# A change to a kernel

A Trainium2 kernel in raw Bass. Each change is traced through the code before it is run; then its result is given, and at the end why.

## The inputs

From the reference program:

~~~python
D_MODEL = 1024
BATCH = 1
SEQ = 256
DEPTH = 2
MOBA_HEAD_DIM = 128
MOBA_HEADS = D_MODEL // (2 * MOBA_HEAD_DIM)
MOBA_BLOCK = 256
MOBA_TOPK = 3
MOBA_QBLOCK = 32
GLA_DV = 128
GLA_HEADS = D_MODEL // (2 * GLA_DV)
GLA_DK = GLA_DV // 2
GLA_GATE_RANK = 16
GLA_GATE_NORM = 16.0
GLA_CHUNK = 64
GDN_DK = 128
GDN_DV = 128
GDN_HEADS = D_MODEL // GDN_DV
GDN_CONV = 4
GDN_CHUNK = 64
RPE_BUCKETS = 32
RPE_MAX_DIST = 2048
N_EXPERTS = 64
TOP_K = 6
N_GROUPS = 8
TOPK_GROUPS = 4
D_EXPERT = 256
D_SHARED = 256
ROUTED_SCALE = 2.5
MOE_BLOCK = 128
DEEPNORM_ALPHA = float((2 * DEPTH) ** 0.25)
DEEPNORM_BETA = float((8 * DEPTH) ** -0.25)
LN_EPS = 1e-5
NORM_EPS = 1e-6
N_EVEN = (DEPTH + 1) // 2
N_ODD = DEPTH // 2
MOBA_W = MOBA_HEADS * MOBA_HEAD_DIM
GLA_QK_W = GLA_HEADS * GLA_DK
GLA_V_W = GLA_HEADS * GLA_DV
EVEN_SPLITS = (MOBA_W, MOBA_W, MOBA_W, GLA_QK_W, GLA_QK_W, GLA_V_W, GLA_V_W, GLA_GATE_RANK)
EVEN_IN = sum(EVEN_SPLITS)
EVEN_MIX = MOBA_W + GLA_V_W
GRID_W = 64
def setup_inputs(seed=0):
    out = dict(first_inputs(seed))
    for name, value in second_inputs(seed + 1).items():
        if name != "x":
            out[name + "_2"] = value
    return out
def setup_inputs(seed=0):
    import zlib
    import numpy as np
    out = dict(_drawn_inputs(seed))
    spreads = {}
    factors = {'rpe_bias': 4.466,
     'ev_gk_w2': 4.68,
     'ev_gk_b': 8.0,
     'ev_norm': 8.0,
     'od_a_log': 3.877,
     'od_dt_bias': 3.18,
     'od_norm': 21.715,
     'ctx_2': 5.701,
     'b_mod_2': 5.454,
     'pool_scale_2': 5.573,
     'q_norm_g_2': 8.0,
     'k_norm_g_2': 8.0,
     'hy_conv_b_2': 8.0,
     'hy_b1_2': 8.0,
     'hy_b2_2': 5.433,
     'hy_freq_2': 8.0}
    for name, (base, spread) in spreads.items():
        noise = np.random.default_rng([zlib.crc32(name.encode()), seed]).standard_normal(out[name].shape)
        drawn = base * np.exp(spread * noise) if base else spread * noise
        out[name] = jnp.asarray(drawn.astype(out[name].dtype))
    for name, factor in factors.items():
        out[name] = (out[name] * factor).astype(out[name].dtype)
    return out
~~~

## The kernel

This version passes the check below. Parts that the changes do not touch are left out, as marked.

~~~python
import math
from contextlib import ExitStack
import numpy as np
import concourse.bass as bass
from concourse import mybir
F32 = mybir.dt.float32
ACT = mybir.ActivationFunctionType
ALU = mybir.AluOpType
AX = mybir.AxisListType
D = 1024
T = 256
NE = 64
ALPHA = float(4 ** 0.25)
STOP = None
CAP = 64
R0, R1 = 3, 1
def shape_constants():
    p = np.arange(128)
    blk = {}
    blk["ident"] = np.eye(128)
    blk["flip"] = np.eye(128)[::-1]
    blk["ones"] = np.ones((128, 128))
    same = (p[:, None] // 64) == (p[None, :] // 64)
    blk["incl"] = (same & (p[:, None] <= p[None, :])).astype(float)
    blk["after"] = (same & (p[:, None] > p[None, :])).astype(float)
    blk["same"] = same.astype(float)
    blk["before"] = (p[:, None] < p[None, :]).astype(float)
    blk["pick"] = (p[:, None] % 32 == np.arange(2)[None, :]).astype(float)
    blk["iota"] = np.broadcast_to(np.arange(64), (128, 64))
    lv = []
    for b in (1, 2, 4, 8, 16, 32):
        pair = (p[:, None] // (2 * b)) == (p[None, :] // (2 * b))
        lv.append(pair & (p[:, None] % (2 * b) >= b) & (p[None, :] % (2 * b) < b))
    blk["level"] = np.stack(lv, 1).reshape(128, -1).astype(float)
    rot = np.zeros((128, 128))
# ... lines 36 to 82 left out
    rs = np.ones((128, 512))
    rs[:, ::64] = 0.0
    blk["rset"] = rs
    eps = np.zeros((128, 4))
# ... lines 87 to 99 left out
class Queue:
    def __init__(self, sem):
        self.sem, self.n, self.ops, self.seen = sem, 0, [], {}
    def wait(self, *toks):
        for t in toks:
            if t is None:
                continue
            if isinstance(t, list):
                self.wait(*t)
                continue
            s, v = t
            if self.seen.get(s.name, 0) < v:
                self.seen[s.name] = v
                self.ops.append(lambda e, s=s, v=v: e.wait_ge(s, v))
    def do(self, fn, *toks, inc=True):
        self.wait(*toks)
        if not inc:
            self.ops.append(fn)
            return None
        self.n += 1
        self.ops.append(lambda e, s=self.sem: fn(e).then_inc(s, 1))
        return (self.sem, self.n)
    def last(self):
        return (self.sem, self.n)
    def enter(self, sem):
        self.kept = (self.sem, self.n, self.ops, dict(self.seen))
        self.sem, self.n, self.ops = sem, 0, []
    def leave(self, flag):
        body = self.ops
        self.sem, self.n, self.ops, self.seen = self.kept
        self.ops.append((flag, body))
    def emit(self, e):
        for n, op in enumerate(self.ops):
            if isinstance(op, tuple):
                flag, body = op
                reg = e.alloc_register(f"flag{n}_{self.sem.name}")
                e.reg_load(reg, flag)
                with e.If_ne(reg, 0):
                    for o in body:
                        o(e)
            else:
                op(e)
class Ring:
    def __init__(self, ids):
        self.ids, self.at = list(ids), 0
        self.free = {i: [] for i in ids}
    def take(self):
        i = self.ids[self.at % len(self.ids)]
        self.at += 1
        return i, self.free[i]
    def rel(self, i, *toks):
        self.free[i] = list(toks)
def build(nc, A, out, at, lo):
    ctx = ExitStack()
    with ctx:
        def sb(name, shape, dt=F32):
            return ctx.enter_context(nc.sbuf_tensor(name, shape, dt))
        def sem(name):
            return ctx.enter_context(nc.semaphore(name))
        pe, act, dve, pool, sp = (Queue(sem("s_" + n)) for n in ("pe", "act", "dve", "pool", "sp"))
        dcount = {}
        def dma(q, dst, src, s, *toks):
            dcount[s.name] = dcount.get(s.name, 0) + 16
            q.wait(*toks)
            q.ops.append(lambda e: e.dma_start(dst, src).then_inc(s, 16))
            return (s, dcount[s.name])
        NS = 6
# ... lines 167 to 171 left out
        xT = sb("xT", [128, 8, T])
        hT = sb("hT", [128, 8, T])
        slab = sb("slab", [128, 9, 2048])
        ps = [ctx.enter_context(nc.psum_tensor(f"ps{i}", [128, 512], F32)) for i in range(8)]
        pr = Ring(range(8))
        def C(name):
            c0, n = at[name]
            return cst[:, c0:c0 + n]
        ident, flip, ones = C("ident"), C("flip"), C("ones")
        eps5, eps6 = C("eps")[:, 0:1], C("eps")[:, 1:2]
        one_c = C("eps")[:, 2:3]
        def S(i, *dims):
            v = slab[:, i, :]
            if len(dims) == 1:
                return v[:, 0:dims[0]]
            if len(dims) == 2:
                return v[:, 0:dims[0] * dims[1]].rearrange("p (a b) -> p a b", b=dims[1])
            return v[:, 0:dims[0] * dims[1] * dims[2]].rearrange("p (a b c) -> p a b c", b=dims[1], c=dims[2])
        def bc(v, n):
            return v.unsqueeze(1).broadcast_to([v.shape[0], n, v.shape[1]])
        def inner(v, n):
            return v.unsqueeze(2).broadcast_to([v.shape[0], v.shape[1], n])
        def mm(o, lhsT, rhs, start, stop, *toks, inc=False, skip=False):
            return pe.do(lambda e: e.matmul(o, lhsT, rhs, start=start, stop=stop, skip_group_check=skip),
                         *toks, inc=inc)
        def tr(o, i, *toks, inc=False):
            n = i.shape[0]
            return pe.do(lambda e: e.transpose(o, i, ident[0:n, 0:n]), *toks, inc=inc)
        def afn(o, i, fn, *toks, scale=1.0, bias=0.0, acc=None):
            return act.do(lambda e: e.activation(o, i, fn, bias=bias, scale=scale, accum_out=acc), *toks)
        def tt(q, o, a, b, op, *toks):
            return q.do(lambda e: e.tensor_tensor(o, a, b, op), *toks)
        def ts(q, o, a, s1, s2, op0, op1, *toks):
            if s2 is None:
                return q.do(lambda e: e.tensor_scalar(o, a, s1, None, op0), *toks)
            return q.do(lambda e: e.tensor_scalar(o, a, s1, s2, op0, op1), *toks)
        def stt(o, a, s, b, op0, op1, *toks):
            return dve.do(lambda e: e.scalar_tensor_tensor(o, a, s, b, op0, op1), *toks)
        def copy(o, i, *toks):
            return dve.do(lambda e: e.tensor_copy(o, i), *toks)
        fill_rate = [0]
        def meet():
            all_ = [q.last() for q in (pe, act, dve, pool)]
            fill(fill_rate[0])
            for q in (pe, act, dve, pool):
                q.wait(*all_)
            return all_
        class Unit:
            pass
        def unit(src, a, b):
            u = Unit()
            u.i, free = wr.take()
            u.v = wplace(u.i)[:, 0:a * b].rearrange("p (a b) -> p a b", b=b)
            u.tok = dma(sp, u.v, src, (wsec[-1] if wsec else wsem)[u.i], *free)
            return u
        def wplace(i):
            return wbuf[:, i, :] if i < NS else (slab[:, 7, :], slab[:, 8, :],
                                                 wP[:, :, :].rearrange("p a b -> p (a b)"))[i - NS]
        def pair_unit(g, u_, k0):
            u = Unit()
            u.i, free = wr.take()
            u.v = wplace(u.i).rearrange("p (k n) -> p k n", n=512)
            for half, w in ((0, g), (1, u_)):
                u.tok = dma(sp, u.v[:, :, half * 256:half * 256 + 256],
                            w.rearrange("(p k) n -> p k n", k=8)[:, k0:k0 + 4, :], wsem[u.i], *free)
            return u
        def cols(w, c0, n):
            return unit(w.rearrange("(p k) n -> p k n", k=8)[:, :, c0:c0 + n], 8, n)
        def rows(w, k0):
            return unit(w.rearrange("(k p) n -> p k n", p=128)[:, k0:k0 + 2, :], 2, w.shape[1])
        def proj_f(w, c0, n, rhs, evac, *ready):
            u = cols(w, c0, n)
            b, free = pr.take()
            pe.wait(u.tok, free, *ready)
            for m in range((n + 127) // 128):
                mc = min(128, n - m * 128)
                for k in range(8):
                    t = mm(ps[b][0:mc, m * 256:(m + 1) * 256], u.v[:, k, m * 128:m * 128 + mc], rhs[:, k, :],
                           k == 0, k == 7, inc=(k == 7))
            wr.rel(u.i, t)
            pr.rel(b, evac(ps[b], t))
        def proj_t(w, c0, n, lhs, evac, *ready):
            u = cols(w, c0, n)
            b, free = pr.take()
            pe.wait(u.tok, free, *ready)
            for m in range(2):
                for k in range(8):
                    t = mm(ps[b][:, m * 256:m * 256 + n], lhs[:, k, m * 128:(m + 1) * 128], u.v[:, k, :],
                           k == 0, k == 7, inc=(k == 7))
            wr.rel(u.i, t)
            pr.rel(b, evac(ps[b], t))
        YB = (4, 5, 6, 7)
        def Y(j):
            return ps[YB[j // 2]][:, (j % 2) * 256:(j % 2) * 256 + 256]
        def down(u, rhs, first, last, *ready):
            pe.wait(u.tok, *ready)
            t = None
            for kk in range(2):
                for j in range(8):
                    fin = kk == 1 and j == 7
                    t = mm(Y(j), u.v[:, kk, j::8], rhs[kk], first and kk == 0 and j % 2 == 0,
                           last and kk == 1 and j % 2 == 1, inc=fin, skip=True)
            wr.rel(u.i, t)
            return t
        def take_y():
            toks = []
            for b in YB:
                toks += pr.free[b]
            pr.ids, pr.at = [0, 1, 2, 3], 0
            return toks
        def give_y(tok):
            for b in YB:
                pr.rel(b, tok)
            pr.ids, pr.at = list(range(8)), 0
# ... lines 286 to 297 left out
        vec = sb("vec", [128, 21, 8])
        small = {}
        def vload(i, src, n=1):
            if n == 1:
                return dma(pool, vec[:, i, :], src.rearrange("(p k) -> p k", k=8), s_sm)
            return dma(pool, vec[:, i:i + n, :], src.rearrange("s (p k) -> p s k", k=8), s_sm)
# ... lines 304 to 320 left out
        def srow(name, src):
            n = src.shape[0]
            place[name] = row[0]
            dma(pool, stage[row[0]:row[0] + n, 1, :], src, s_sm)
            row[0] += n
# ... lines 326 to 352 left out
        t_sm = dma(pool, adt[:, 1, :], A["od_dt_bias"].broadcast_to([128, 8]), s_sm)
        def vc(i, j):
            return vec[:, i, j:j + 1]
        def cv1(name, j=0):
            r = place[name] + j
            return colv[:, 1, r:r + 1]
        pe.wait(t_in, t_sm)
        b, free = pr.take()
        tr(ps[b][:, 0:96], stage[0:96, 0, :])
# ... lines 362 to 366 left out
        pr.rel(b, t_cols)
        def to_features(src, dst, tok):
            last = None
            for k2 in range(4):
                b, free = pr.take()
                pe.wait(free, tok)
                for kk in range(2):
                    for m in range(2):
# ... lines 375 to 385 left out
        mods = sb("mods", [128, 18, 8])
# ... lines 387 to 391 left out
        m_done = {}
        def half_section(w, s, half, base, ctx_too=False):
            def first():
                wv = w.rearrange("(p k) n -> p k n", k=8)
# ... lines 396 to 399 left out
                for q in range(2):
                    pe.wait(us[q].tok)
                    for i in range(4):
                        t = mm(ps[b][32 * i:32 * i + 32, :], cz[:, 0 if base < 12 else 1, 4 * q + i, :],
# ... lines 404 to 427 left out
        for l in range(2):
            for s_ in range(6):
                for hf in range(2):
                    tasks.append(half_section(A["ada_w"][l], s_, hf, 6 * l))
        for l in range(2):
            for s_ in range(3):
                for hf in range(2):
                    tasks.append(half_section(A["w_mod_2"][l], s_, hf, 12 + 3 * l, l == 0 and s_ < 2))
        t_left = [len(tasks)]
        def fill(n):
            for _ in range(n):
                if tasks:
                    f, g = tasks.pop(0)
                    later.append((g, f()))
                if len(later) > 1 or (later and not tasks):
                    g, x = later.pop(0)
                    g(*x)
        def fill_to(n):
            while len(tasks) > n:
                fill(1)
            while later:
                g, x = later.pop(0)
                g(*x)
            return dve.last()
        def mc(base, s, j):
            return mods[:, base + s, j:j + 1]
        def scale_shift(dst, src, g, bcol, *toks):
            for j in range(8):
                t = ts(dve, dst[:, j, :], src[:, j, :], g(j), bcol(j), ALU.mult, ALU.add, *toks)
            return t
        def col_sum(src, n, scale_tok, *toks):
            b, free = pr.take()
            pe.wait(free, *toks)
            for k in range(n):
                t = mm(ps[b][:, 0:256], ones, src[:, k, :], k == 0, k == n - 1, inc=(k == n - 1))
            return b, t
        rs_t = sb("rs_t", [128, 2, 512])
        eps_a = {1e-5: eps5, 1e-6: eps6}
        def rsqrt(o, tmp, src, scale, eps, *toks):
            t = afn(tmp, src, ACT.Ln, *toks, scale=scale, bias=eps_a[eps])
            return afn(o, tmp, ACT.Exp, t, scale=-0.5)
        def norm_to(dst, src, sq, eps, tok, mean=True):
            rs = rs_t[:, 0, 0:256]
            if mean:
                b, t = col_sum(src, 8, None, tok)
                t = ts(dve, rs_t[:, 1, 256:512], ps[b][:, 0:256], 1.0 / D, None, ALU.mult, None, t)
                pr.rel(b, t)
                tok = tt(dve, src, src, bc(rs_t[:, 1, 256:512], 8), ALU.subtract, t)
            t = afn(sq, src, ACT.Square, tok)
            b, t = col_sum(sq, 8, None, t)
            t = rsqrt(rs, rs_t[:, 1, 0:256], ps[b][:, 0:256], 1.0 / D, eps, t)
            pr.rel(b, t)
            return tt(dve, dst, src, bc(rs, 8), ALU.mult, t, tok)
        def residual(base, gsec, t_y, vi, l, hbase, hsec):
            u, sq = S(8, 8, 256), S(7, 8, 256)
            meet()
            t = ts(dve, u, xT[:, :, :], ALPHA, None, ALU.mult, None)
            for j in range(8):
                t = stt(u[:, j, :], Y(j), mc(base, gsec, j), u[:, j, :], ALU.mult, ALU.add, t_y, t)
            give_y(t)
            t = norm_to(u, u, sq, 1e-5, t)
            t = scale_shift(xT, u, lambda j: vc(vi + l, j), lambda j: vc(vi + 2 + l, j), t)
            if hbase is not None:
                t = scale_shift(hT, xT, lambda j: mc(hbase, hsec + 1, j), lambda j: mc(hbase, hsec, j), t)
            return t
        def out_proj(w, src, *ready):
            toks = take_y()
            for q in range(4):
                u = rows(w, 2 * q)
                t = down(u, [src[:, 2 * q, :], src[:, 2 * q + 1, :]], q == 0, q == 3, toks, *ready)
            return t
        rtS = sb("rtS", [128, 2, 66])
        rtG = sb("rtG", [128, 2, 12])
        rt8 = sb("rt8", [128, 2, 8, 8])
        rtm = S(6, 768).rearrange("p (a m e) -> p a m e", a=6, m=2)
        wT = rs_t[0:64, 0, 0:256]
        wov = rtm[:, 5, :, :]
        hid = S(0, 8, 256).rearrange("p (h m) n -> p h m n", m=2)
        hsg = S(1, 2, 256)
        flags = sb("flags", [1, 2], mybir.dt.int32)
        t_sent = pool.do(lambda e: e.memset(rtS[:, :, :], -2e38))
        t_sent = pool.do(lambda e: e.memset(rtG[:, :, :], -2e38), t_sent)
        def route(l, t_h):
            b, free = pr.take()
            u = cols(A["moe_router_w"][l], 0, 64)
            pe.wait(free, t_h, u.tok)
            for m in range(2):
                for k in range(8):
# ... lines 516 to 518 left out
            lg = ps[b][:, 0:128].rearrange("p (m e) -> p m e", m=2)
            sc, sel, gm, wk = rtm[:, 0, :, :], rtm[:, 1, :, :], rtm[:, 2, :, 0:8], rtm[:, 3, :, :]
            t = afn(sc, lg, ACT.Exp, t, scale=-1.0)
            pr.rel(b, t)
            t = ts(dve, sc, sc, 1.0, None, ALU.add, None, t)
            t = dve.do(lambda e: e.reciprocal(sc, sc), t)
            t = tt(dve, sel, sc, bc(rtb[:, l, :], 2), ALU.add, t)
            for m in range(2):
                for g in range(8):
# ... lines 528 to 584 left out
        def moe_rest(l):
# ... lines 586 to 610 left out
            for e in range(NE + 1):
                if e < NE:
# ... lines 613 to 621 left out
                    for m in range(2):
                        b, free = gu.take()
                        pe.wait(ug.tok, uu.tok, free)
                        for half, u in ((0, ug), (1, uu)):
                            for k in range(8):
# ... lines 627 to 649 left out
        def moe(l, t_h):
# ... lines 651 to 667 left out
            for m in range(2):
                b, free = pr.take()
                pe.wait(ug.tok, uu.tok, free)
                for half, u in ((0, ug), (1, uu)):
                    for k in range(8):
# ... lines 673 to 686 left out
            P = [pm[:, i, :].rearrange("p (m n) -> p m n", m=2) for i in range(2)]
            PW = [pm[:, 2 + i, :].rearrange("p (m n) -> p m n", m=2) for i in range(2)]
# ... lines 689 to 693 left out
            NG, NP = NE // 4, NE // 2
# ... lines 695 to 733 left out
            def scatter(q):
                pe.wait(t_S[q])
                for j in range(8):
                    t = mm(Y(j), ys[:, q % 2, j::8], tp[:, q % 2, 256:512], False, q == NP - 1 and j % 2 == 1,
                           inc=(j == 7), skip=True)
                return t
# ... lines 740 to 743 left out
            for q in range(NP):
# ... lines 745 to 755 left out
                for k in range(8):
                    k0 = k // 4 * 4
                    for i, e in enumerate(es):
                        u = us[(e, k0)]
                        if k == k0:
                            pe.wait(u.tok)
                        fin = k % 4 == 3
                        t = mm(ps[b][64 * i:64 * i + 64, :], xg[g % 2][:, k, o + 64 * i:o + 64 * i + 64],
# ... lines 764 to 784 left out
                for half in range(2):
                    b, free = pr.take()
                    pe.wait(free, t_t)
                    for kk in range(2):
                        for i in range(2):
                            pe.wait(ud[i].tok)
                            fin = kk == 1
                            t = mm(ps[b][64 * i:64 * i + 64, :],
# ... lines 793 to 804 left out
        scr = nc.dram_tensor("scr_tab", [4, 512], F32, kind="Internal")
        s_tab = sem("s_tab")
        stat = sb("stat", [128, 4, 16])
        def softmax_T(score_b, n, col, t_s, dst):
            pass
        def even_mixer(t_h):
# ... lines 811 to 819 left out
            P = S(5, 8, 256)
            PT = S(6, 8, 256)
            def to(dst, scale=1.0, a=True, n=512):
                def ev(p, t):
                    if a:
                        return afn(dst, p[:, 0:n], ACT.Copy, t, scale=scale)
                    return ts(dve, dst, p[:, 0:n], scale, None, ALU.mult, None, t)
                return ev
            def flat(v):
                return v.rearrange("p a b -> p (a b)")
            b, free = pr.take()
# ... lines 831 to 842 left out
            def to_t(dst, i):
                def ev(p, t):
                    return copy(dst[:, :, 256 * i:256 * i + 256], p[:, :].rearrange("p (m n) -> p m n", m=2), t)
                return ev
# ... lines 847 to 941 left out
            for c in range(4):
# ... lines 943 to 949 left out
                if c:
                    for h in (0, 2, 1, 3):
                        po, j = (h % 2) * 64, h // 2
                        t = mm(ps[b][:, h * 64:h * 64 + 64], st[po:po + 64, j, :],
                               qe[po:po + 64, j, c * 64:c * 64 + 64], False, True, t if h < 2 else None,
                               inc=(h >= 2), skip=True)
                t_o = afn(oT[:, :, c * 64:c * 64 + 64], ps[b][:, 0:256].rearrange("p (h i) -> p h i", h=4),
                          ACT.Copy, t)
                pr.rel(b, t_o)
                if c < 3:
# ... lines 960 to 966 left out
                    for j in range(2):
                        u = ps[b][:, j * 128:j * 128 + 128]
                        if c == 0:
                            t1 = copy(st[:, j, :], u, t)
                        else:
                            t1 = stt(st[:, j, :], st[:, j, :], dl[:, j * 4 + c:j * 4 + c + 1], u, ALU.mult,
                                     ALU.add, t)
                    pr.rel(b, t1)
            t = gated_norm(oT, gg, mix[:, 4:8, :], 4, cv1("evn"), t_o)
            meet()
            return out_proj(A["ev_w_out"][0], mix, t)
        def gated_norm(oT, gate, dst, n, wcol, tok):
            sq = S(8, 8, 256)
            t_s = afn(gate[:, 0:n, :], gate[:, 0:n, :], ACT.Silu, tok)
            t = afn(sq[:, 0:n, :], oT, ACT.Square, tok, t_s)
            for i in range(n // 2):
                b, free = pr.take()
                t1 = mm(ps[b][:, :], ones, sq[:, 2 * i:2 * i + 2, :], True, True, free, t, inc=True)
                r = sq[:, 2 * i:2 * i + 2, :].rearrange("p a b -> p (a b)")
                t2 = rsqrt(r, rs_t[:, i % 2, :], ps[b][:, :], 1.0 / 128, 1e-6, t1, dve.last())
                pr.rel(b, t2)
            t = stt(dst, oT, wcol, sq[:, 0:n, :], ALU.mult, ALU.mult, t2, t_cols)
            return tt(dve, dst, dst, gate[:, 0:n, :], ALU.mult, t, t_s)
        raw = misc[:, 0:3 * 518].rearrange("p (r m n) -> p r m n", r=3, m=2)
        gds = sb("gds", [128, 16, 16])
        t_raw = pool.do(lambda e: e.memset(raw[:, :, :, 0:3], 0.0))
        def delta_mixer(t_h):
            w = A["od_w_in"][0]
            qT, kT, vT, gate = S(0, 8, 256), S(1, 8, 256), S(2, 8, 256), S(3, 8, 256)
            rr = Ring(range(3))
            def flat(v):
                return v.rearrange("p a b -> p (a b)")
            ba = gds[:, 0:4, :].rearrange("p a b -> p (a b)")[:, 0:32].rearrange("p (m n) -> p m n", m=2)
            proj_t(w, 4096, 16, hT, lambda p, t: copy(ba, p[:, :].rearrange("p (m n) -> p m n", m=2)[:, :, 0:16], t),
                   t_h)
            be = gds[:, 4, :].rearrange("p (m n) -> p m n", m=2)
            gg = gds[:, 5, :].rearrange("p (m n) -> p m n", m=2)
            tz = gds[:, 6, :].rearrange("p (m n) -> p m n", m=2)
            ea = gds[:, 7, 0:8]
            t = afn(be, ba[:, :, 0:8], ACT.Exp, dve.last(), scale=-1.0)
            t = ts(dve, be, be, 1.0, None, ALU.add, None, t)
            t = dve.do(lambda e: e.reciprocal(be, be), t)
            t = tt(dve, gg, ba[:, :, 8:16], bc(adt[:, 1, :], 2), ALU.add, t)
            t = afn(tz, gg, ACT.Abs, t)
            t = afn(tz, tz, ACT.Exp, t, scale=-1.0)
            s1 = gds[:, 12, :].rearrange("p (m n) -> p m n", m=2)
            s2 = gds[:, 13, :].rearrange("p (m n) -> p m n", m=2)
            qq = gds[:, 14, :].rearrange("p (m n) -> p m n", m=2)
            t = ts(dve, s1, tz, 2.0, None, ALU.add, None, t)
            t = dve.do(lambda e: e.reciprocal(s1, s1), t)
            t = tt(dve, s1, s1, tz, ALU.mult, t)
            t = tt(dve, s2, s1, s1, ALU.mult, t)
            t = ts(dve, qq, s2, 1.0 / 15, None, ALU.mult, None, t)
            for n in (13, 11, 9, 7, 5, 3):
                t = stt(qq, qq, 1.0 / n, s2, ALU.add, ALU.mult, t)
            t = stt(qq, qq, 1.0, s1, ALU.add, ALU.mult, t)
            t = ts(dve, tz, qq, 2.0, None, ALU.mult, None, t)
# ... lines 1024 to 1040 left out
            DL = gds[:, 10:12, :].rearrange("p a b -> p (a b)")
# ... lines 1042 to 1044 left out
            t1 = afn(een, een, ACT.Exp, t1)
            t1 = afn(DL, ps[b][:, 32:64], ACT.Exp, t1)
            pr.rel(b, t1)
            def conv(dst, j0):
                def ev(p, t):
# ... lines 1050 to 1053 left out
                    for m in range(2):
# ... lines 1055 to 1058 left out
                        for k in range(1, 4):
                            t1 = stt(o, x[:, k:k + 256], colv[:, 0, k * 24 + j:k * 24 + j + 1], o, ALU.mult,
                                     ALU.add, t1)
                    rr.rel(r, t1)
                    afn(dst, dst, ACT.Silu, t1)
                    return tl
                return ev
            for s, dst in ((0, qT), (1, kT), (2, vT)):
                for i in range(4):
                    proj_f(w, s * 1024 + 256 * i, 256, hT, conv(dst[:, 2 * i:2 * i + 2, :], s * 8 + 2 * i), t_h)
            for i in range(4):
                g = gate[:, 2 * i:2 * i + 2, :]
                proj_f(w, 3072 + 256 * i, 256, hT,
                       lambda p, t, g=g: afn(g, p[:, :].rearrange("p (m n) -> p m n", m=2), ACT.Copy, t), t_h)
            meet()
            sq, rn = S(4, 8, 256), S(5, 8, 256)
            for x, scale in ((qT, 128 ** -0.5), (kT, 1.0)):
                t = afn(sq, x, ACT.Square, dve.last(), pe.last())
                for i in range(4):
                    b, free = pr.take()
                    t1 = mm(ps[b][:, :], ones, sq[:, 2 * i:2 * i + 2, :], True, True, free, t, inc=True)
                    t2 = rsqrt(flat(rn[:, 2 * i:2 * i + 2, :]), rs_t[:, i % 2, :], ps[b][:, :], 1.0, 1e-6, t1,
                               dve.last())
                    pr.rel(b, t2)
                t = stt(x, x, scale, rn, ALU.mult, ALU.mult, t2)
            meet()
            kg, ke, vt = S(4, 16, 128), S(5, 16, 128), S(6, 16, 128)
            for i in range(4):
                b, free = pr.take()
                pe.wait(free)
                for j in range(4):
                    h, m = 2 * i + j // 2, j % 2
                    t = tr(ps[b][:, j * 128:j * 128 + 128], kT[:, h, m * 128:m * 128 + 128], inc=(j == 3))
                t = afn(flat(ke[:, 4 * i:4 * i + 4, :]), ps[b][:, :], ACT.Copy, t)
                pr.rel(b, t)
                for j in range(4):
                    h, m = 2 * i + j // 2, j % 2
                    g = 4 * i + j
# ... lines 1097 to 1101 left out
                for j in range(4):
                    h, m = 2 * i + j // 2, j % 2
                    t = tr(ps[b][:, j * 128:j * 128 + 128], vT[:, h, m * 128:m * 128 + 128], inc=(j == 3))
                t = afn(flat(vt[:, 4 * i:4 * i + 4, :]), ps[b][:, :], ACT.Copy, t)
                pr.rel(b, t)
            meet()
            GM, DT = S(8, 4, 4, 128), S(2, 16, 128)
# ... lines 1109 to 1120 left out
            AT, QK = S(7, 16, 128), S(8, 16, 128)
# ... lines 1122 to 1156 left out
            for lv in range(6):
                M = C("level")[:, lv * 128:(lv + 1) * 128]
# ... lines 1159 to 1186 left out
            KC = S(7, 16, 128)
# ... lines 1188 to 1200 left out
            for c in range(4):
# ... lines 1202 to 1219 left out
                for h in range(8):
# ... lines 1221 to 1223 left out
                    if c:
                        t = mm(o, st[:, h, :], qT[:, h, c * 64:c * 64 + 64], False, True, inc=True)
                t_o = afn(oT[:, :, c * 64:c * 64 + 64], ps[b][:, :].rearrange("p (h i) -> p h i", h=8), ACT.Copy, t)
                pr.rel(b, t_o)
                if c < 3:
                    for i in range(2):
# ... lines 1230 to 1235 left out
                        for j in range(4):
                            h = 4 * i + j
                            u = ps[b][:, j * 128:j * 128 + 128]
                            if c == 0:
                                t1 = copy(st[:, h, :], u, t)
                            else:
                                t1 = stt(st[:, h, :], st[:, h, :], DL[:, c * 8 + h:c * 8 + h + 1], u, ALU.mult,
                                         ALU.add, t)
                        pr.rel(b, t1)
            mix = S(0, 8, 256)
            meet()
            t = gated_norm(oT, gate, mix, 8, cv1("odn"), t_o)
            meet()
            return out_proj(A["od_w_out"][0], mix, t)
        wP = sb("wP", [128, 16, 128])
        def rms_mod(src, base, gi, tok, dst, mcols=None):
            u, sq = S(8, 8, 256), S(7, 8, 256)
            t = afn(sq, src, ACT.Square, tok)
            b, t = col_sum(sq, 8, None, t)
            t = rsqrt(rs_t[:, 0, 0:256], rs_t[:, 1, 0:256], ps[b][:, 0:256], 1.0 / D, 1e-6, t)
            pr.rel(b, t)
            t = tt(dve, u, src, bc(rs_t[:, 0, 0:256], 8), ALU.mult, t, tok)
            for j in range(8):
                if mcols is None:
                    sc, sh = mc(base, 1, j), mc(base, 0, j)
                else:
                    sc, sh = mcols[:, 1, j:j + 1], mcols[:, 0, j:j + 1]
                t1 = ts(dve, u[:, j, :], u[:, j, :], vc(gi, j), sc, ALU.mult, ALU.mult, t, t_sm)
                t2 = ts(dve, dst[:, j, :], u[:, j, :], sh, None, ALU.add, None, t1)
            return t2
        s_cx = sem("s_cx")
        def attn_layer(t_x):
            w = A["ev_w_in_2"][0]
            free = meet()
            cin = S(6, 2, 1024)
            t = dma(pool, cin, A["ctx_2"][0].rearrange("(t p) n -> p t n", p=128), s_cx, *free)
            cT, hc = S(5, 8, 256), S(4, 8, 256)
            t = to_features(cin, cT, t)
            t_c = rms_mod(cT, 12, 8, t, hc, modc)
            meet()
            t_h = rms_mod(xT[:, :, :], 12, 8, t_x, hT)
            meet()
            def flat(v):
                return v.rearrange("p a b -> p (a b)")
            q = S(0, 8, 256)
# ... lines 1281 to 1284 left out
            def to(dst):
                return lambda p, t: afn(flat(dst), p[:, :], ACT.Copy, t)
            proj_f(w, 0, 256, hT, to(av), t_h)
            proj_f(w, 256, 256, hT, to(ag), t_h)
            for i in range(3):
                proj_f(w, 512 + 256 * i, 256, hT, to(q[:, 2 * i:2 * i + 2, :]), t_h)
            for c0, dst in ((1280, kk), (1536, None)):
                u = cols(w, c0, 256)
                for src, o in ((hc, 0), (hT, 1)):
                    b, free = pr.take()
                    pe.wait(u.tok, free, t_h, t_c)
                    for m in range(2):
                        for k in range(8):
                            a1 = u.v[:, k, m * 128:m * 128 + 128] if dst is not None else \
                                src[:, k, m * 128:m * 128 + 128]
                            a2 = src[:, k, :] if dst is not None else u.v[:, k, :]
                            t = mm(ps[b][:, m * 256:m * 256 + 256], a1, a2, k == 0, k == 7, inc=(k == 7))
                    if dst is not None:
                        t1 = copy(flat(kk[:, 2 * o:2 * o + 2, :]), ps[b][:, :], t)
                    else:
                        t1 = copy(flat(v[:, 2 * o:2 * o + 2, :]), ps[b][:, :], t)
                    pr.rel(b, t1)
                wr.rel(u.i, t)
            for i in range(3):
                proj_f(w, 1792 + 256 * i, 256, hT, to(bg[:, 2 * i:2 * i + 2, :]), t_h)
            meet()
            sq = S(7, 8, 256)
            rn = S(6, 8, 256)
            for x, n, nm in ((q, 6, "qn"), (kk, 4, "kn")):
                t = afn(sq[:, 0:n, :], x[:, 0:n, :], ACT.Square, dve.last(), pe.last())
                for i in range(n // 2):
                    b, free = pr.take()
                    t1 = mm(ps[b][:, :], ones, sq[:, 2 * i:2 * i + 2, :], True, True, free, t, inc=True)
                    t2 = rsqrt(flat(rn[:, 2 * i:2 * i + 2, :]), rs_t[:, i % 2, :], ps[b][:, :], 1.0 / 128, 1e-6,
                               t1, dve.last())
                    pr.rel(b, t2)
                t = stt(x[:, 0:n, :], x[:, 0:n, :], cv1(nm), rn[:, 0:n, :], ALU.mult, ALU.mult, t2)
            meet()
            for x, j in [(q, j) for j in range(6)] + [(kk, 2), (kk, 3)]:
                b, free = pr.take()
                t = mm(ps[b][:, 0:256], C("rot"), x[:, j, :], True, True, free, t_c2, inc=True)
                t = tt(dve, ps[b][:, 256:512], ps[b][:, 0:256], C("sinr"), ALU.mult, t)
                t1 = tt(dve, x[:, j, :], x[:, j, :], C("cosr"), ALU.mult, t)
                t = tt(dve, x[:, j, :], x[:, j, :], ps[b][:, 256:512], ALU.add, t1)
                pr.rel(b, t)
            t = None
            kr = wP[:, 0:8, :].rearrange("p a b -> p (a b)").rearrange("p (g n) -> p g n", g=2)
            for g in range(2):
                copy(kr[:, g, 0:256], kk[:, g, :], dve.last())
                t = copy(kr[:, g, 256:512], kk[:, 2 + g, :])
            mix = S(7, 8, 256)
            meet()
            P = S(4, 4, 512)
            PT = S(5, 2, 4, 256)
            scale = 128 ** -0.5
            for hp in range(3):
                for i in range(4):
# ... lines 1342 to 1345 left out
                    t = dve.do(lambda e, b=b, i=i: e.tensor_reduce(stat[:, 0, i:i + 1], ps[b][:, :], AX.X,
                                                                   ALU.max), t)
                    t = ts(dve, stat[:, 0, i:i + 1], stat[:, 0, i:i + 1], -scale, None, ALU.mult, None, t)
                    t = afn(P[:, i, :], ps[b][:, :], ACT.Exp, t, pe.last(), bias=stat[:, 0, i:i + 1], scale=scale,
                            acc=stat[:, 1, i:i + 1])
                    pr.rel(b, t)
                    t = dve.do(lambda e, i=i: e.reciprocal(stat[:, 2, i:i + 1], stat[:, 1, i:i + 1]), t)
                    tp = ts(dve, P[:, i, :], P[:, i, :], stat[:, 2, i:i + 1], None, ALU.mult, None, t)
                for i in range(2):
# ... lines 1355 to 1411 left out
        nrm = sb("nrm", [128, 2, 12])
        def sin_layer(dst, src, bi, tok):
            x, k = hd[:, 4, :], hd[:, 5, :]
            fr = colv[0:64, 2, 2:3]
# ... lines 1416 to 1426 left out
        def hyena_layer(t_x):
# ... lines 1428 to 1434 left out
            meet()
            def flat(v):
                return v.rearrange("p a b -> p (a b)")
            b, free = pr.take()
# ... lines 1439 to 1490 left out
            KR = [S(4, 1536), S(5, 1536)]
            KI = [S(6, 1536), S(7, 1536)]
            DC = C("dc").rearrange("p (a b) -> p a b", a=2)
            DS = C("ds").rearrange("p (a b) -> p a b", a=2)
# ... lines 1495 to 1538 left out
            CT = C("dct").rearrange("p (a b) -> p a b", a=2)
            ST = C("dst").rearrange("p (a b) -> p a b", a=2)
            zt = wP[:, 0:12, :].rearrange("p a b -> p (a b)").rearrange("p (m n) -> p m n", m=2)
            ZR, ZI = S(8, 2048)[:, 0:768], S(8, 2048)[:, 768:1536]
            tmp = kc_x[:, :, :].rearrange("p a b -> p (a b)")[:, 0:768]
            YR = [hT[:, :, :].rearrange("p a b -> p (a b)")[:, 0:768],
                  hT[:, :, :].rearrange("p a b -> p (a b)")[:, 768:1536]]
            YI = [yib[:, 0, :], yib[:, 1, :]]
# ... lines 1547 to 1588 left out
            FC = C("fc").rearrange("p (a b) -> p a b", a=2)
            FS = C("fs").rearrange("p (a b) -> p a b", a=2)
            PQ = S(1, 8, 256)
# ... lines 1592 to 1602 left out
            for j in range(2):
# ... lines 1604 to 1606 left out
                for q, mat in ((0, FC), (1, FS)):
                    for m in range(2):
                        t = mm(ps[b][:, 0:256], PQ[:, 2 * q + m, j * 128:j * 128 + 128], mat[:, m, :], n == 0,
                               n == 3, inc=(n == 3))
                        n += 1
                t = afn(yt[:, j, :], ps[b][:, 0:256], ACT.Copy, t, scale=1.0 / 256)
                pr.rel(b, t)
            u = unit(A["fn_w_2"][0].rearrange("(k p) n -> p k n", p=128), 2, 256)
            for j in range(2):
                b, free = pr.take()
                pe.wait(free, u.tok, act.last())
                for c in range(2):
                    t = mm(ps[b][:, 0:256], u.v[:, c, j * 128:j * 128 + 128], yt[:, c, :], c == 0, c == 1,
                           inc=(c == 1))
                t1 = tt(dve, z[:, 6 + j, :], ps[b][:, 0:256], gt[:, 6 + j, :], ALU.mult, t)
                pr.rel(b, t1)
            wr.rel(u.i, t)
            t = tt(dve, z[:, 0:6, :], z[:, 0:6, :], gt[:, 0:6, :], ALU.mult, t1)
            meet()
            t_y = out_proj(A["od_w_out_2"][0], z, t)
            for j in range(8):
                t = stt(xT[:, j, :], Y(j), mc(15, 2, j), xT[:, j, :], ALU.mult, ALU.add, t_y)
            give_y(t)
            return t
        yib = misc[:, 0:1536].rearrange("p (a n) -> p a n", a=2)
        def whole():
            t_m = fill_to(36 - 4)
            t_h = scale_shift(hT, xT, lambda j: mc(0, 1, j), lambda j: mc(0, 0, j), t_m, t_x)
            if STOP == "h0":
                return t_h
            fill_rate[0] = R0
            t_y = even_mixer(t_h)
            fill_rate[0] = 0
            t_h = residual(0, 2, t_y, 0, 0, 0, 3)
            if STOP == "x1":
                return t_h
            t_y = moe(0, t_h)
            fill_to(12)
            t_h = residual(0, 5, t_y, 4, 0, 6, 0)
            if STOP == "x2":
                return t_h
            fill_rate[0] = R1
            t_y = delta_mixer(t_h)
            fill_rate[0] = 0
            t_h = residual(6, 2, t_y, 0, 1, 6, 3)
            if STOP == "x3":
                return t_h
            t_y = moe(1, t_h)
            t_xx = residual(6, 5, t_y, 4, 1, None, 0)
            if STOP == "x4":
                return t_xx
            fill_to(0)
            t_xx = attn_layer(t_xx)
            if STOP == "x5":
                return t_xx
            return hyena_layer(t_xx)
        t_end = whole()
        meet()
        u, sq = S(8, 8, 256), S(7, 8, 256)
        if STOP is None:
            t = afn(sq, xT[:, :, :], ACT.Square, t_end)
            b, t = col_sum(sq, 8, None, t)
            t = rsqrt(rs_t[:, 0, 0:256], rs_t[:, 1, 0:256], ps[b][:, 0:256], 1.0 / D, 1e-6, t)
            pr.rel(b, t)
            t = tt(dve, u, xT[:, :, :], bc(rs_t[:, 0, 0:256], 8), ALU.mult, t)
            for j in range(8):
                t1 = ts(dve, u[:, j, :], u[:, j, :], vc(10, j), None, ALU.mult, None, t, t_sm)
            t = t1
        else:
            t = copy(u, xT[:, :, :], t_end)
        xo = S(6, 2, 1024)
        for m in range(2):
            for k2 in range(2):
                b, free = pr.take()
                pe.wait(free, t)
                for kk in range(4):
                    tp = tr(ps[b][:, kk * 128:kk * 128 + 128], u[:, 4 * k2 + kk, m * 128:m * 128 + 128],
                            inc=(kk == 3))
                o = xo[:, m, :].rearrange("p (f k) -> p k f", k=8)[:, 4 * k2:4 * k2 + 4, :]
                t1 = copy(o, ps[b][:, :].rearrange("p (k f) -> p k f", k=4), tp)
                pr.rel(b, t1)
        s_out = sem("s_out")
        t = dma(sp, out[0].rearrange("(t p) n -> p t n", p=128), xo, s_out, t1)
        sp.wait(t)
        block = ctx.enter_context(nc.Block())
        @block.sync
        def _(e):
            sp.emit(e)
        @block.gpsimd
        def _(e):
            pool.emit(e)
        @block.scalar
        def _(e):
            act.emit(e)
        @block.vector
        def _(e):
            dve.emit(e)
        @block.tensor
        def _(e):
            pe.emit(e)
def kernel(**inputs):
# ... lines 1708 to 1714 left out
    for name, a in list(inputs.items()) + [("consts", consts)]:
        a = _np.ascontiguousarray(a)
        arrays[f"in_{name}"] = a
        args[name] = nc.dram_tensor(f"in_{name}", a.shape, _mybir.dt.from_np(a.dtype), kind="ExternalInput").ap()
    o = nc.dram_tensor("out_0", (1, 256, 1024), _mybir.dt.float32, kind="ExternalOutput").ap()
# ... lines 1720 to 1723 left out
~~~

## The check

Each version is built for the chip and then run in the instruction-level simulator with its race detector on. The run must end, and the outputs must be finite and agree with the reference within bounds. A version can fail by a data race, a semaphore race, a deadlock, NaN or inf, wrong values, a read of memory that it has not written, or a refusal by the build. The simulator fills memory that was never written with NaN and refuses most reads of bytes that still belong to an earlier tile.

## Change 1, to the kernel above

~~~diff
--- before.py
+++ after.py
@@ -13,7 +13,7 @@
 ALPHA = float(4 ** 0.25)
 STOP = None
 CAP = 64
-R0, R1 = 3, 1
+R0, R1 = 3, 2
 def shape_constants():
     p = np.arange(128)
     blk = {}
@@ -462,34 +462,59 @@
                 t = mm(ps[b][:, 0:256], ones, src[:, k, :], k == 0, k == n - 1, inc=(k == n - 1))
             return b, t
         rs_t = sb("rs_t", [128, 2, 512])
-        eps_a = {1e-5: eps5, 1e-6: eps6}
+        comb = sb("comb", [128, 4, 8])
+        rs_free = [[], []]
         def rsqrt(o, tmp, src, scale, eps, *toks):
-            t = afn(tmp, src, ACT.Ln, *toks, scale=scale, bias=eps_a[eps])
-            return afn(o, tmp, ACT.Exp, t, scale=-0.5)
-        def norm_to(dst, src, sq, eps, tok, mean=True):
-            rs = rs_t[:, 0, 0:256]
-            if mean:
-                b, t = col_sum(src, 8, None, tok)
-                t = ts(dve, rs_t[:, 1, 256:512], ps[b][:, 0:256], 1.0 / D, None, ALU.mult, None, t)
-                pr.rel(b, t)
-                tok = tt(dve, src, src, bc(rs_t[:, 1, 256:512], 8), ALU.subtract, t)
-            t = afn(sq, src, ACT.Square, tok)
-            b, t = col_sum(sq, 8, None, t)
-            t = rsqrt(rs, rs_t[:, 1, 0:256], ps[b][:, 0:256], 1.0 / D, eps, t)
+            t = ts(dve, tmp, src, scale, eps, ALU.mult, ALU.add, *toks)
+            t = dve.do(lambda e: e.reciprocal(tmp, tmp), t)
+            return afn(o, tmp, ACT.Sqrt, t)
+        def rsqrt2(o, i, src, scale, eps, *toks):
+            t = rsqrt(o, rs_t[:, i % 2, :], src, scale, eps, *toks, *rs_free[i % 2])
+            rs_free[i % 2] = [t]
+            return t
+        def rstd(src, sq, eps, tok):
+            b, free = pr.take()
+            pe.wait(free)
+            for i in range(4):
+                t = afn(sq[:, 2 * i:2 * i + 2, :], src[:, 2 * i:2 * i + 2, :], ACT.Square, tok[i])
+                pe.wait(t)
+                for k in (2 * i, 2 * i + 1):
+                    t = mm(ps[b][:, 0:256], ones, sq[:, k, :], k == 0, k == 7, inc=(k == 7))
+            t = rsqrt(rs_t[:, 0, 0:256], rs_t[:, 1, 0:256], ps[b][:, 0:256], 1.0 / D, eps, t)
             pr.rel(b, t)
-            return tt(dve, dst, src, bc(rs, 8), ALU.mult, t, tok)
-        def residual(base, gsec, t_y, vi, l, hbase, hsec):
+            return t
+        def residual(base, gsec, t_y, vi, l, hbase, hsec, alpha=True):
             u, sq = S(8, 8, 256), S(7, 8, 256)
             meet()
-            t = ts(dve, u, xT[:, :, :], ALPHA, None, ALU.mult, None)
+            g0, b0, g1, b1 = (comb[:, i, :] for i in range(4))
+            f = ALPHA if alpha else 1.0
+            ts(dve, g0, vec[:, vi + l, :], f, None, ALU.mult, None, dve.last())
+            ts(dve, b0, vec[:, vi + 2 + l, :], f, None, ALU.mult, None)
+            if hbase is not None:
+                tt(dve, g1, vec[:, vi + l, :], mods[:, hbase + hsec + 1, :], ALU.mult)
+                t = tt(dve, b1, vec[:, vi + 2 + l, :], mods[:, hbase + hsec + 1, :], ALU.mult)
+                tt(dve, b1, b1, mods[:, hbase + hsec, :], ALU.add, t)
+            b, free = pr.take()
+            pe.wait(free)
             for j in range(8):
-                t = stt(u[:, j, :], Y(j), mc(base, gsec, j), u[:, j, :], ALU.mult, ALU.add, t_y, t)
+                t = stt(u[:, j, :], Y(j), mc(base, gsec, j), xT[:, j, :], ALU.mult, ALU.add, t_y)
+                t1 = mm(ps[b][:, 0:256], ones, u[:, j, :], j == 0, j == 7, t, inc=(j == 7))
             give_y(t)
-            t = norm_to(u, u, sq, 1e-5, t)
-            t = scale_shift(xT, u, lambda j: vc(vi + l, j), lambda j: vc(vi + 2 + l, j), t)
-            if hbase is not None:
-                t = scale_shift(hT, xT, lambda j: mc(hbase, hsec + 1, j), lambda j: mc(hbase, hsec, j), t)
-            return t
+            toks = []
+            for i in range(4):
+                o = u[:, 2 * i:2 * i + 2, :]
+                toks.append(stt(o, bc(ps[b][:, 0:256], 2), -1.0 / D, o, ALU.mult, ALU.add, t1))
+            pr.rel(b, toks[-1])
+            r = rs_t[:, 0, 0:256]
+            t = rstd(u, sq, 1e-5, toks)
+            for i in range(4):
+                o = u[:, 2 * i:2 * i + 2, :]
+                t1 = tt(dve, o, o, bc(r, 2), ALU.mult, t)
+                for j in (2 * i, 2 * i + 1):
+                    t2 = afn(xT[:, j, :], u[:, j, :], ACT.Identity, t1, scale=g0[:, j:j + 1], bias=b0[:, j:j + 1])
+                    if hbase is not None:
+                        t2 = ts(dve, hT[:, j, :], u[:, j, :], g1[:, j:j + 1], b1[:, j:j + 1], ALU.mult, ALU.add, t1)
+            return t2
         def out_proj(w, src, *ready):
             toks = take_y()
             for q in range(4):
@@ -983,7 +1008,7 @@
                 b, free = pr.take()
                 t1 = mm(ps[b][:, :], ones, sq[:, 2 * i:2 * i + 2, :], True, True, free, t, inc=True)
                 r = sq[:, 2 * i:2 * i + 2, :].rearrange("p a b -> p (a b)")
-                t2 = rsqrt(r, rs_t[:, i % 2, :], ps[b][:, :], 1.0 / 128, 1e-6, t1, dve.last())
+                t2 = rsqrt2(r, i, ps[b][:, :], 1.0 / 128, 1e-6, t1)
                 pr.rel(b, t2)
             t = stt(dst, oT, wcol, sq[:, 0:n, :], ALU.mult, ALU.mult, t2, t_cols)
             return tt(dve, dst, dst, gate[:, 0:n, :], ALU.mult, t, t_s)
@@ -1250,18 +1275,15 @@
         wP = sb("wP", [128, 16, 128])
         def rms_mod(src, base, gi, tok, dst, mcols=None):
             u, sq = S(8, 8, 256), S(7, 8, 256)
-            t = afn(sq, src, ACT.Square, tok)
-            b, t = col_sum(sq, 8, None, t)
-            t = rsqrt(rs_t[:, 0, 0:256], rs_t[:, 1, 0:256], ps[b][:, 0:256], 1.0 / D, 1e-6, t)
-            pr.rel(b, t)
-            t = tt(dve, u, src, bc(rs_t[:, 0, 0:256], 8), ALU.mult, t, tok)
-            for j in range(8):
-                if mcols is None:
-                    sc, sh = mc(base, 1, j), mc(base, 0, j)
-                else:
-                    sc, sh = mcols[:, 1, j:j + 1], mcols[:, 0, j:j + 1]
-                t1 = ts(dve, u[:, j, :], u[:, j, :], vc(gi, j), sc, ALU.mult, ALU.mult, t, t_sm)
-                t2 = ts(dve, dst[:, j, :], u[:, j, :], sh, None, ALU.add, None, t1)
+            g1 = comb[:, 0, :]
+            sc, sh = (mods[:, base + 1, :], mods[:, base, :]) if mcols is None else (mcols[:, 1, :], mcols[:, 0, :])
+            t_c = tt(dve, g1, vec[:, gi, :], sc, ALU.mult, dve.last(), t_sm)
+            t = rstd(src, sq, 1e-6, [tok] * 4)
+            for i in range(4):
+                o = u[:, 2 * i:2 * i + 2, :]
+                t1 = tt(dve, o, src[:, 2 * i:2 * i + 2, :], bc(rs_t[:, 0, 0:256], 2), ALU.mult, t, tok)
+                for j in (2 * i, 2 * i + 1):
+                    t2 = ts(dve, dst[:, j, :], u[:, j, :], g1[:, j:j + 1], sh[:, j:j + 1], ALU.mult, ALU.add, t1, t_c)
             return t2
         s_cx = sem("s_cx")
         def attn_layer(t_x):
@@ -1315,8 +1337,8 @@
                 for i in range(n // 2):
                     b, free = pr.take()
                     t1 = mm(ps[b][:, :], ones, sq[:, 2 * i:2 * i + 2, :], True, True, free, t, inc=True)
-                    t2 = rsqrt(flat(rn[:, 2 * i:2 * i + 2, :]), rs_t[:, i % 2, :], ps[b][:, :], 1.0 / 128, 1e-6,
-                               t1, dve.last())
+                    t2 = rsqrt2(flat(rn[:, 2 * i:2 * i + 2, :]), i, ps[b][:, :], 1.0 / 128, 1e-6,
+                               t1)
                     pr.rel(b, t2)
                 t = stt(x[:, 0:n, :], x[:, 0:n, :], cv1(nm), rn[:, 0:n, :], ALU.mult, ALU.mult, t2)
             meet()
@@ -1632,6 +1654,7 @@
         def whole():
             t_m = fill_to(36 - 4)
             t_h = scale_shift(hT, xT, lambda j: mc(0, 1, j), lambda j: mc(0, 0, j), t_m, t_x)
+            t_x0 = ts(dve, xT[:, :, :], xT[:, :, :], ALPHA, None, ALU.mult, None, t_h)
             if STOP == "h0":
                 return t_h
             fill_rate[0] = R0
@@ -1641,7 +1664,7 @@
             if STOP == "x1":
                 return t_h
             t_y = moe(0, t_h)
-            fill_to(12)
+            fill_to(14)
             t_h = residual(0, 5, t_y, 4, 0, 6, 0)
             if STOP == "x2":
                 return t_h
@@ -1652,7 +1675,7 @@
             if STOP == "x3":
                 return t_h
             t_y = moe(1, t_h)
-            t_xx = residual(6, 5, t_y, 4, 1, None, 0)
+            t_xx = residual(6, 5, t_y, 4, 1, None, 0, False)
             if STOP == "x4":
                 return t_xx
             fill_to(0)
@@ -1664,16 +1687,15 @@
         meet()
         u, sq = S(8, 8, 256), S(7, 8, 256)
         if STOP is None:
-            t = afn(sq, xT[:, :, :], ACT.Square, t_end)
-            b, t = col_sum(sq, 8, None, t)
-            t = rsqrt(rs_t[:, 0, 0:256], rs_t[:, 1, 0:256], ps[b][:, 0:256], 1.0 / D, 1e-6, t)
-            pr.rel(b, t)
-            t = tt(dve, u, xT[:, :, :], bc(rs_t[:, 0, 0:256], 8), ALU.mult, t)
-            for j in range(8):
-                t1 = ts(dve, u[:, j, :], u[:, j, :], vc(10, j), None, ALU.mult, None, t, t_sm)
-            t = t1
+            t = rstd(xT, sq, 1e-6, [t_end] * 4)
+            for i in range(4):
+                o = u[:, 2 * i:2 * i + 2, :]
+                t1 = tt(dve, o, xT[:, 2 * i:2 * i + 2, :], bc(rs_t[:, 0, 0:256], 2), ALU.mult, t)
+                for j in (2 * i, 2 * i + 1):
+                    t2 = ts(dve, u[:, j, :], u[:, j, :], vc(10, j), None, ALU.mult, None, t1, t_sm)
+            t = t2
         else:
-            t = copy(u, xT[:, :, :], t_end)
+            t = ts(dve, u, xT[:, :, :], 1 / ALPHA if STOP in ('x1', 'x2', 'x3') else 1.0, None, ALU.mult, None, t_end)
         xo = S(6, 2, 1024)
         for m in range(2):
             for k2 in range(2):
~~~

### Trace

1. The hunks, in order.
- `R1` goes from 1 to 2, so more modulation tasks run per `meet()`.
- `comb` (128 B per partition) and `rs_free` are new.
- `rsqrt` changes from ACT Ln plus ACT Exp to DVE `ts`, DVE `reciprocal` and ACT Sqrt.
- `rsqrt2` adds a wait on `rs_free[i % 2]`. `rstd` replaces part of `norm_to`.
- `residual` folds gains into `comb`, accumulates a column sum in a bank from 0..3, and writes `xT` by ACT and `hT` by DVE.
- `gated_norm` and the attention q/k norm call `rsqrt2`. `rms_mod` uses `comb` and `rstd`.
- `whole` pre-scales `xT`, changes `fill_to(12)` to `fill_to(14)`, and passes `False` once. The final norm uses `rstd`.
- No hunk lies between 983..1014 and 1250, so the `rsqrt` call in `delta_mixer` keeps its text.

2. `R1` and `fill_to(14)`: are the modulation columns present when read?
There are 24 + 12 = 36 tasks. `fill_to(14)` completes 22, which is layer 0 plus sections 0 to 4 of layer 1.
`residual(0, 5, ..., 6, 0)` reads sections 0 and 1 of base 6. `residual(6, 2, ..., 6, 3)` reads sections 2, 3 and 4. All are done.
Section 5 of layer 1 is tasks 22 and 23, read by `residual(6, 5, ...)`. `delta_mixer` prints at least five `meet()` calls at rate 2, so ten or more pops follow. Since `later` holds one entry back, both are finished there.
The bodies in `half_section` are left out, so bank use by a pending half is not judged.

3. `comb` in `residual`: who writes before each read?
The four DVE writes follow `meet()`, which makes DVE wait on all earlier ACT and DVE work, so old readers are done. `b1` is read back in the add only after its wait on `t`.
ACT reads `g0[:, j:j + 1]` after `t1`, a DVE token numbered above all four writes. `g1` and `b1` are read by DVE after its own wait on `t1`. This is ordered.
`vec` arrives by DMA on `s_sm`. PE waits `t_sm` before its first transposes, and the DVE chain descends from that wait.

4. The column sum in `residual`: can its bank collide with Y?
`take_y` left `pr.ids` at [0, 1, 2, 3] and Y occupies 4 to 7. For j = 0, `stt` writes `u[:, 0, :]`, then `mm` waits on that token with start true. The middle trip j = 4 accumulates. At j = 7 it stops and increments.
`stt(o, bc(ps[b][:, 0:256], 2), ...)` waits on that `t1`. It has one PSUM tensor input and one SBUF input; the Trainium skill's PSUM page allows at most one tensor input from PSUM on VectorE. It closes.

5. `rstd`: four ACT squares write slices of `sq`, and PE waits on each before its two matmuls. The k = 7 token goes to `rsqrt`. DVE writes `rs_t[:, 1, 0:256]` and ACT writes `rs_t[:, 0, 0:256]`. Each user in `residual` or the final norm follows a `meet()`, so earlier ACT reads of the scratch are finished.

6. Scaling: `t_x0` multiplies `xT` by ALPHA after `t_h`, and `residual` then adds `xT` unscaled by a factor. Each residual puts `f` in `g0` and `b0`, so the next `xT` is already scaled, while `hT` uses unscaled gains. The fourth call passes `False`. The values agree with the old formula.

7. The new `rsqrt` moves the first write of `tmp` from ACT to DVE. Is reuse of `tmp` ordered at every caller?
In the old form Ln wrote `tmp` and Exp read it, both on ACT, whose queue the Trainium skill calls strict FIFO. Reuse needed no token from another engine. Now DVE writes and ACT reads, so a second write needs DVE to wait for the ACT Sqrt.

8. `gated_norm` with n = 8: i = 0, 1, 2, 3 uses slots 0, 1, 0, 1. At i = 2 `*rs_free[i % 2]` holds the Sqrt token of i = 0, so DVE waits for it. The attention norm, n = 6, reuses slot 0 at i = 2 with the same wait. Both close on the `rs_free` line.

9. `delta_mixer` keeps `t2 = rsqrt(flat(rn[:, 2 * i:2 * i + 2, :]), rs_t[:, i % 2, :], ps[b][:, :], 1.0, 1e-6, t1, dve.last())`. Does anything order i = 2 after the Sqrt of i = 0?
- i = 0: DVE `ts` writes `rs_t[:, 0, :]`, `reciprocal` updates it, ACT Sqrt waits for that and reads `rs_t[:, 0, :]`.
- i = 1: the same on `rs_t[:, 1, :]`.
- i = 2: DVE `ts` writes `rs_t[:, 0, :]` again. Its waits are `t1` and `dve.last()`.
`dve.last()` is the reciprocal of i = 1, a DVE token whose own chain is the matmul of i = 1 and earlier DVE work. No Sqrt is in it.
`t1` is the PE matmul of i = 2, waiting on `free` and `t`. `t` is the ACT Square issued before all four Sqrts, so reaching it says nothing of them.

10. Could `free` supply the order? `pr` rotates over eight banks. The four trips for q take four different banks, and the four for k take the other four. The bank of i = 2 was last released by work before the preceding `meet()`. The Sqrt token of i = 0 is stored only for the bank of i = 0. The path fails.

11. Could an earlier wait by DVE cover it? No `meet()` stands inside the loop; the next is after both x passes. The later `stt(x, x, scale, rn, ...)` waits on `t2` of i = 3, which is after the write at i = 2. So ACT's read of `rs_t[:, 0, :]` at i = 0 and DVE's write at i = 2 have no ordering. The same holds for slot 1 at i = 1 and i = 3, and again in the k pass. The Sqrt may usually finish first by timing, but no wait says so.

12. Remaining places. `rms_mod` writes `comb[:, 0, :]` after `dve.last()`, and the attention `meet()` covers ACT's old reads. Its dst writes wait on `t1` and `t_c`. In the final norm, `u` is written by DVE and read after `t2`, the last DVE token. How `moe` orders refills of slab 8 against ACT's last Identity read is in lines left out, and is not guessed at.

13. Weighing: the tasks, `comb`, the banks and the scaling hold. The `rsqrt` call left in `delta_mixer` has a write-after-read across DVE and ACT with no wait, present on every schedule as a missing order. The race detector is forecast to report a data race on `rs_t`; wrong values would be second.

Verdict before the run: it fails with a data race (chance of passing: 5 in 100).

### Result

The version failed with a data race.

~~~text
RaceCondition: Single-core race (core 0)
WRITE(rs_t) without proper synchronization with prior op READ(rs_t) which is Activation instruction #223, but this WRITE is only synchronized with Activation instructions through #222.
Prior Instruction I-3073 : ACT Activation wait:S[s_dve]>=722 out=[dt.float32@slab_set+10240:[[18432, 128], [1, 512]]] in=[dt.float32@rs_t_set:[[1024, 128], [1, 512]], 0, 1, 0] func=ActivationFunctionType.Sqrt  update:S[s_act]++1
Current Instruction I-5991 : DVE TensorScalarPtr wait:S[s_dve]>=724 out=[dt.float32@rs_t_set:[[1024, 128], [1, 512]]] in=[dt.float32@ps0_set:[[512, 128], [1, 512]], 1, 0.000001] op0=AluOpType.mult reverse0=False op1=AluOpType.add reverse1=False apply_transpose=False is_tensor_scalar_addr=False is_scalar_tensor_tensor=False is_tensor_tensor_scan=False negate_second_output=False  update:S[s_dve]++1
~~~

## Trying a fix

Step 9 found it. READ Activation #223, I-3073, is the Sqrt of i = 0: slab offset 10240 is 5 * 2048, the start of rn, and 722 its reciprocal. WRITE I-5991, TensorScalarPtr at i = 2, waits for s_dve 724, the reciprocal of i = 1; #222 is the Square.

~~~diff
--- before.py
+++ after.py
@@ -1103,5 +1103,5 @@
                     b, free = pr.take()
                     t1 = mm(ps[b][:, :], ones, sq[:, 2 * i:2 * i + 2, :], True, True, free, t, inc=True)
-                    t2 = rsqrt(flat(rn[:, 2 * i:2 * i + 2, :]), rs_t[:, i % 2, :], ps[b][:, :], 1.0, 1e-6, t1,
+                    t2 = rsqrt2(flat(rn[:, 2 * i:2 * i + 2, :]), i, ps[b][:, :], 1.0, 1e-6, t1,
                                dve.last())
                     pr.rel(b, t2)
~~~

With rsqrt2, DVE waits for the last Sqrt on the same slot before its ts, within a pass and from the q pass into the k pass. The waited Sqrt depends only on earlier work, so no cycle arises, and no memory is added. The remaining risk is a second fault later on: the final moe, attention, or left-out hyena lines that may call rsqrt with their own scratch. Earlier mixer and moe work likely ran already. Chance of passing: 83 in 100.

The patched version passed the check.

The passing run confirms that the wait held in `rs_free` closes the race under the detector; the patched version was not run on a chip. The patch cures the fault, and gives up only the unsafe start of a slot's refill before its last Sqrt. The kept `dve.last()` was in the call before and does not order DVE's write after ACT's last Sqrt on the slot. Passing `act.last()` in the same call would also serve, but for i = 2 it waits for the Sqrt of i = 1 too.

## Why change 1 failed

The deciding rule is in the Trainium skill's architecture overview: engines run in parallel and synchronise only through semaphores. Before the change Ln wrote `tmp` and Exp read it, both on ACT, and the Exp of i = 1 waited for the Ln of i = 1, issued after the Exp of i = 0, so reuse of a slot at i = 2 was covered. A chip could overwrite `tmp` before Sqrt has read it and give wrong norms; that was not run.

The trace in hindsight. Steps 9 to 11 decided it, and they hold. Step 10's words on the bank's last release partly rest on left-out lines, since `meet()` takes `all_` before calling `fill`; the reported pair does not depend on that. Step 3 counts four DVE writes to `comb`; where `hbase` is given there are five, since `b1` is written twice, and all of them come before `t1`, so its conclusion stands. The patched version has the same task counts, `comb` and scaling, so those parts passed this check in the simulator. Step 12's doubt about slab 8 in `moe` stays unread in code, though the passing run raised nothing there. No second fault showed.

To carry over. When a helper's scratch write moves to another engine than its reader, check every remaining caller that reuses the scratch: a wait on the writer's own last token does not by itself cover the reader's last use.
